# A change to a kernel

A Trainium2 kernel in raw Bass. Each change is traced through the code before it is run; then its result is given, and at the end why.

## The inputs

From the reference program:

~~~python
D_MODEL = 1024
BATCH = 1
SEQ = 512
DEPTH = 2
HEAD_DIM = 64
A_HEADS = 8
A_KV_HEADS = 2
A_GROUP = A_HEADS // A_KV_HEADS
A_WINDOW = 128
A_BLOCK = 128
A_BAND_BLOCKS = 3
B_HEADS = 8
GRID_W = 64
B_MAX_ROWS = 8
B_WIN_C = 16
B_QBLOCK_C = 16
B_KBAND_C = 32
FFN_HIDDEN = -(-8 * D_MODEL // (3 * 256)) * 256
ROPE_THETA = 10000.0
EPS = 1e-6
NEG = -1e30
A_Q_W = A_HEADS * HEAD_DIM
A_KV_W = A_KV_HEADS * HEAD_DIM
B_W = B_HEADS * HEAD_DIM
IN_WIDTHS = [A_Q_W, A_KV_W, A_KV_W, B_W, B_W, B_W, D_MODEL, D_MODEL]
IN_COLS = sum(IN_WIDTHS)
IN_SPLITS = np.cumsum(IN_WIDTHS)[:-1].tolist()
RET_HEADS = 4
RET_HEAD_DIM = 128
RET_WIDTH = RET_HEADS * RET_HEAD_DIM
RET_CHUNK = 128
ROPE_BASE = 10000.0
HGRN_HEADS = 4
HGRN_HEAD_DIM = 128
HGRN_WIDTH = HGRN_HEADS * HGRN_HEAD_DIM
HGRN_CHUNK = 32
CONV_WIDTH = 512
CONV_KERNEL = 31
N_BRANCH = 3
D_FF = 2816
FFN_CONV_KERNEL = 3
ALPHA = (2.0 * DEPTH) ** 0.25
BETA = (8.0 * DEPTH) ** -0.25
LN_EPS = 1e-5
D_IN = sum(IN_SEGMENTS)
def setup_inputs(seed=0):
    out = dict(first_inputs(seed))
    for name, value in second_inputs(seed + 1).items():
        if name != "x":
            out[name + "_2"] = value
    return out
def setup_inputs(seed=0):
    import zlib
    import numpy as np
    out = dict(_drawn_inputs(seed))
    spreads = {}
    factors = {'attn_norm_g': 2.806,
     'q_norm_a': 8.0,
     'k_norm_a': 8.0,
     'sink_a': 8.0,
     'q_norm_b': 6.513,
     'k_norm_b': 6.383,
     'conv_ln_g_2': 2.845,
     'conv_ln_b_2': 2.936}
    for name, (base, spread) in spreads.items():
        noise = np.random.default_rng([zlib.crc32(name.encode()), seed]).standard_normal(out[name].shape)
        drawn = base * np.exp(spread * noise) if base else spread * noise
        out[name] = __import__('jax').numpy.asarray(drawn.astype(out[name].dtype))
    for name, factor in factors.items():
        out[name] = (out[name] * factor).astype(out[name].dtype)
    return out
~~~

## The kernel

This version passes the check below. Parts that the changes do not touch are left out, as marked.

~~~python
import numpy as np
import concourse.bass as bass
from concourse import mybir
P = 128
SEQ = 512
TT = SEQ // P
D = 1024
DC = D // P
DEPTH = 2
PANEL = 2048
RAW_SLOTS = 2
SPLIT_SLOTS = 2
EPS1 = 1e-6
EPS2 = 1e-5
NEG = -1e30
ALPHA = (2.0 * DEPTH) ** 0.25
FFN_CHUNKS = 22
FFN_PARTS = ((0, 8), (8, 8), (16, 6))
A_HEADS = 8
REL_ROW, REL_ROWS, REL_PAD = 31, 15, 16
CONV_K = 31
LEVELS = (1, 2, 4, 8, 16, 32, 64)
# ... lines 23 to 25 left out
ALU = mybir.AluOpType
ACT = mybir.ActivationFunctionType
# ... lines 28 to 30 left out
def offsets(widths):
    out, at = {}, 0
    for k, w in widths.items():
        out[k] = at
        at += w
    return out, at
# ... lines 37 to 40 left out
    def __init__(self, sems, known):
        self.sems, self.known = sems, known
        self.count, self.found = {e: 0 for e in sems}, {}
    def mark(self, eng, *names):
        self.count[eng] += 1
        for name in names:
            assert name not in self.found, name
            self.found[name] = (eng, self.count[eng])
        return self.sems[eng], 1
    def after(self, *name):
        if self.known is None:
            return self.sems["pe"], 1
        eng, count = self.known[name]
        return self.sems[eng], count
class Ring:
    def __init__(self, n, first=0):
        self.n, self.first, self.i, self.owner, self.slot, self.prev = n, first, 0, {}, {}, {}
    def take(self, name):
        s = self.first + self.i % self.n
        self.i += 1
        assert name not in self.slot, name
        self.slot[name], self.prev[name] = s, self.owner.get(s)
        self.owner[s] = name
class Schedule:
    def __init__(self):
        self.items, self.loads, self.splits = [], [], []
        self.wide, self.small, self.long = Ring(3, 0), Ring(4, 3), Ring(1, 7)
        self.tmp = {}
        self.last_use = {}
        self.planned = []
        self.panels = 0
    def add(self, *item):
        self.items.append(item)
    def split_ahead(self, upto):
        while len(self.splits) < min(upto, len(self.planned)):
            src, words = self.planned[len(self.splits)]
            self.splits.append(self.panels)
            self.panels += 1
            self.loads.append(("w", src, words, len(self.splits) - 1))
            self.add("split", len(self.splits) - 1, words)
    def bias(self, l, h):
        self.loads.append(("bias", (l, h), 0, None))
    def raw(self, src, name):
        self.loads.append(("ada", src, PANEL, name))
        self.panels += 1
        return self.panels - 1
    def product(self, n, nk, width, cols, rhs, k_outer=False, gap=None):
        self.split_ahead(n + SPLIT_SLOTS)
        for _, job in cols:
# ... lines 90 to 102 left out
        for i, (cc, job) in enumerate(cols):
            for k0 in range(0, nk, 4):
                def piece(i=i, cc=cc, job=job, k0=k0):
                    if i == 0 and k0 == 0:
                        self.split_ahead(n + SPLIT_SLOTS)
                    if k0 == 0:
                        self.wide.take(job)
                    self.add("mm", n, width, [(k, cc, job) for k in range(k0, min(nk, k0 + 4))], nk, rhs)
                    if then and k0 + 4 >= nk:
                        then(job)
                yield piece
    def temp(self, ring, n, name):
        self.tmp.setdefault(ring, Ring(n)).take(name)
    def bank(self, job):
        return next(r.slot[job] for r in (self.wide, self.small, self.long) if job in r.slot)
    def before(self, name):
        return next(r.prev[name] for r in (self.wide, self.small, self.long, *self.tmp.values()) if name in r.slot)
def plan_panels(s, per_layer, narrow):
    for l in range(DEPTH):
        for i in range(per_layer):
            s.planned.append((l * per_layer + i, narrow.get(i, PANEL)))
PANELS1, PANELS2, ADA_PANELS = 63, 76, 24
NARROW_WORDS = FFN_PARTS[-1][1] * 256
PROJ_WORDS = 4 * 256
def rms_sum(s, l, w, c):
    if c == 0:
        s.small.take(("ss", l, w))
    s.temp("sq", 2, ("sq", l, w, c))
    s.add("ssq", l, w, c)
def rms_apply(s, l, w):
    s.temp("rs", 2, ("rs", l, w))
    s.add("rstd", l, w)
    for k in range(DC):
        s.temp("hf", 2, ("hf", l, w, k))
        s.add("h", l, w, k)
# ... lines 138 to 147 left out
        def evacuate(c):
            if c == 5 or c >= 14:
                s.temp("vf", 2, ("vf", l, c))
            else:
                s.temp("sq", 2, ("sq", l, c))
                s.temp("qn", 4, ("qn", l, c))
            s.add("evz", l, c)
# ... lines 155 to 183 left out
        def gap(pieces=1):
            for _ in range(pieces):
                if todo:
                    todo.pop(0)()
        def ada_panel():
            if ada[0] < ADA_PANELS:
                job = ("ada", l, ada[0])
                idx = s.raw(l * ADA_PANELS + ada[0], job)
                s.wide.take(job)
                s.add("ada", l, ada[0], idx)
                s.add("evada", l, ada[0])
                ada[0] += 1
        lag = []
        for p in range(3, 9):
            def then(job):
                evacuate(job[2])
                lag.append(job[2])
                if len(lag) > 2:
                    finish(lag.pop(0))
# ... lines 203 to 257 left out
    def gated(job):
        s.temp("sg", 2, ("sg", l, br, job[3]))
        s.add("evgate", l, br, job[3])
    def mixed(job):
        c = job[3]
        if br == 0:
            s.temp("ym", 8, ("ym", l, c))
        else:
            s.temp("mt", 2, ("mt", l, br, c))
        s.add("evmix", l, br, c)
# ... lines 268 to 297 left out
def out_stages(s, n, l, summed):
    for p in range(4):
        s.product(n, 8, 256, [(j, ("out", l, 2 * p + j)) for j in range(2)], ("M", l), k_outer=(p == 0))
        n += 1
        for c in (2 * p, 2 * p + 1):
            s.add("evout", l, c)
        for c in (2 * p - 2, 2 * p - 1):
            if c >= 0:
                summed(c)
    summed(6)
    summed(7)
    return n
# ... lines 310 to 373 left out
        def gap():
            if conv:
                run(conv.pop(0))
            if chain:
                run(chain.pop(0))
        def finish(branch, h):
            while any(it[2:4] == (branch, h) for it in chain):
                run(chain.pop(0))
# ... lines 382 to 428 left out
def mean_sum(s, l, w, c):
    if c == 0:
        s.small.take(("mn", l, w))
    s.add("lnsum", l, w, c)
def layer_norm_stages(s, l, w, after):
    s.small.take(("ss", l, w))
    for k in range(DC):
        s.temp("sq", 2, ("sq", l, w, k))
        s.add("lnc", l, w, k)
    s.temp("rs", 2, ("rs", l, w))
    s.add("rstd", l, w)
    for k in range(DC):
        s.add("lnx", l, w, k)
        if after:
            s.temp("hf", 2, ("hf", *after, k))
            s.add("h", *after, k)
def psum_banks(nc, tag):
    return [nc.psum_tensor(f"bank{b}_{tag}", [P, 512], F32) for b in range(8)]
class Map:
    def __init__(self, nc, tag, at, end):
        self.nc, self.tag, self.at, self.end = nc, tag, at, end
    def put(self, name, shape, dtype=F32):
        words = int(np.prod(shape[1:]))
        t = self.nc.alloc_sbuf_tensor_at(f"{name}_{self.tag}", shape, dtype, offset=self.at)
        self.at += (words * 4 + 31) // 32 * 32
        assert self.at <= self.end, (name, self.at, self.end)
        return t
    def region(self, nbytes):
        r = Map(self.nc, self.tag, self.at, self.at + nbytes)
        self.at += nbytes
        assert self.at <= self.end, (self.at, self.end)
        return r
    def again(self, start, end):
        return Map(self.nc, self.tag, start, end)
def perm_out(ap):
    return ap.rearrange("p (c r) -> p r c", r=8)
def token_tiles(t):
    if t == 0:
        return (1, 0), 384
    if t == TT - 1:
        return (3, 2), 0
    return (t - 1, t, t + 1), 128
SC_AT = (0, 256, 640, 1024)
class Common:
    def __init__(self, nc, tag, s, steps, keep, mem, landed):
        self.nc, self.tag, self.s, self.steps, self.keep, self.landed = nc, tag, s, steps, keep, landed
        self.raw = [mem.put(f"raw{i}", [P, PANEL]) for i in range(RAW_SLOTS)]
        self.whi = [mem.put(f"whi{i}", [P, PANEL], R32) for i in range(SPLIT_SLOTS)]
        self.wlo = [mem.put(f"wlo{i}", [P, PANEL], R32) for i in range(SPLIT_SLOTS)]
        self.Hhi = mem.put("Hhi", [P, DC, SEQ], R32)
        self.Hlo = mem.put("Hlo", [P, DC, SEQ], R32)
    def reuse(self, eng, name):
        prev = self.s.before(name)
        if prev is not None:
            eng.wait_ge(*self.steps.after("free", prev))
    def wait_landed(self, eng, i):
        eng.wait_ge(self.landed[i % RAW_SLOTS], 16 * (i // RAW_SLOTS + 1))
    def load_panels(self, sp, weights, ada, load_bias=None):
        panels = []
        for kind, src, words, who in self.s.loads:
            if kind == "bias":
                load_bias(*src)
                continue
# ... lines 492 to 498 left out
    def split_hi(self, act, n, words):
        i = self.s.splits[n]
        self.wait_landed(act, i)
        if n >= SPLIT_SLOTS:
            act.wait_ge(*self.steps.after(*self.s.last_use[n - SPLIT_SLOTS]))
        self.nc.scalar.activation(self.whi[n % SPLIT_SLOTS][:, 0:words], self.raw[i % RAW_SLOTS][:, 0:words],
                                  ACT.Copy).then_inc(*self.steps.mark("act", ("whi", n)))
    def split_lo(self, dve, n, words):
        i = self.s.splits[n]
        dve.wait_ge(*self.steps.after("whi", n))
        self.nc.vector.tensor_tensor(self.wlo[n % SPLIT_SLOTS][:, 0:words], self.raw[i % RAW_SLOTS][:, 0:words],
                                     self.whi[n % SPLIT_SLOTS][:, 0:words].bitcast(F32),
                                     ALU.subtract).then_inc(*self.steps.mark("dve", ("wlo", n)))
    def products(self, pe, seen, n, width, pieces, nk, rhs):
        slot = n % SPLIT_SLOTS
        whi = self.whi[slot][:, 0:PANEL].rearrange("p (k n) -> p k n", n=width)
        wlo = self.wlo[slot][:, 0:PANEL].rearrange("p (k n) -> p k n", n=width)
        if ("w", n) not in seen:
            seen.add(("w", n))
            pe.wait_ge(*self.steps.after("whi", n))
            pe.wait_ge(*self.steps.after("wlo", n))
        for k, cc, job in pieces:
            xhi, xlo, ready = self.operand(rhs, k)
            if k == 0:
                self.reuse(pe, job)
            if ready not in seen:
                seen.add(ready)
                pe.wait_ge(*self.steps.after(*ready))
# ... lines 527 to 533 left out
    def operand(self, rhs, k):
        if rhs[0] == "H":
            return self.Hhi[:, k], self.Hlo[:, k], ("h",) + rhs[1:] + (k,)
        if rhs[0] == "Y":
            c = 4 * rhs[2] + k
            return self.Uhi[:, c], self.Ulo[:, c], ("y", rhs[1], c, "split")
        if rhs[0] == "M":
            return self.Mhi[:, k], self.Mlo[:, k], ("m", rhs[1], k)
        return self.Uhi[:, k], self.Ulo[:, k], ("u", rhs[1], FFN_PARTS[rhs[2]][0] + k)
    def out_of(self, job):
        return self.bank[self.s.bank(job)]
    def slot(self, ring, name):
        return self.s.tmp[ring].slot[name]
    def root(self, act, dve, job, rs, scale, eps):
        nc, steps = self.nc, self.steps
        tile = self.rs[self.slot("rs", rs)][:]
        if act is not None:
            self.reuse(act, rs)
            act.wait_ge(*steps.after(*job))
            nc.scalar.activation(tile, self.out_of(job)[:], ACT.Sqrt, bias=self.keep.eps[eps][:, 0:1],
                                 scale=scale).then_inc(*steps.mark("act", ("root",) + rs, ("free", job)))
        if dve is not None:
            dve.wait_ge(*steps.after("root", *rs))
            nc.vector.reciprocal(tile, tile).then_inc(*steps.mark("dve", ("recip",) + rs))
        return tile
def gate_stage(k, act, l, br, c):
    s, steps = k.s, k.steps
    job, sg = ("gate", l, br, c), ("sg", l, br, c)
    act.wait_ge(*steps.after(*job))
    k.reuse(act, sg)
    k.nc.scalar.activation(k.sg[k.slot("sg", sg)][:], k.out_of(job)[:], ACT.Sigmoid)\
        .then_inc(*steps.mark("act", sg, ("free", job)))
def mix_stage(k, eng, which, l, br, last, c):
    nc, steps = k.nc, k.steps
    job, sg, ym, mt = ("yp", l, br, c), ("sg", l, br, c), ("ym", l, c), ("mt", l, br, c)
# ... lines 569 to 586 left out
def split_stage(k, eng, which, src, hi, lo, ready, name, frees):
    nc, steps = k.nc, k.steps
    if which == "act":
        eng.wait_ge(*steps.after(*ready))
        nc.scalar.activation(hi, src, ACT.Copy).then_inc(*steps.mark("act", ("hi",) + name))
    if which == "pool":
        eng.wait_ge(*steps.after("hi", *name))
        nc.gpsimd.tensor_tensor(lo, src, hi.bitcast(F32), ALU.subtract)\
            .then_inc(*steps.mark("pool", name, ("free", frees)))
def build_tables(nc, dve, act, steps, name, pos_i, inv, tmp, cos, sin, known_pos):
    TWO_PI = 2.0 * np.pi
# ... lines 598 to 600 left out
    MAGIC = 12582912.0
    ang, n, r = tmp
    if dve is not None:
        dve.wait_ge(*known_pos)
        nc.vector.tensor_copy(n, pos_i).then_inc(*steps.mark("dve", (name, "pos")))
# ... lines 606 to 637 left out
    def __init__(self, nc, mem):
        self.X = mem.put("X", [P, DC, SEQ])
        self.mod = mem.put("mod", [P, DEPTH, 48])
        self.ident = mem.put("ident", [P, P])
        self.ones = mem.put("ones", [P, P])
        self.eps = {EPS1: mem.put("eps1", [P, 1]), EPS2: mem.put("eps2", [P, 1])}
def rms_square(k, act, l, w, c):
    steps = k.steps
    sq = ("sq", l, w, c)
    k.reuse(act, sq)
    if l > 0 or w == "ffn":
        act.wait_ge(*steps.after("x", l, w, c))
    k.nc.scalar.activation(k.sq[k.slot("sq", sq)][:], k.keep.X[:, c], ACT.Square).then_inc(*steps.mark("act", sq))
def square_sum(k, pe, l, w, c):
    steps = k.steps
    sq, job = ("sq", l, w, c), ("ss", l, w)
    if c == 0:
        k.reuse(pe, job)
    pe.wait_ge(*steps.after(*sq))
    names = [("free", sq)] + ([job] if c == DC - 1 else [])
    k.nc.tensor.matmul(k.out_of(job)[:], k.keep.ones[:], k.sq[k.slot("sq", sq)][:], start=(c == 0), stop=(c == DC - 1),
                       skip_group_check=True).then_inc(*steps.mark("pe", *names))
def block_one(nc, io, known, banks=None):
    from contextlib import ExitStack
    s = schedule_one()
    with ExitStack() as ctx:
        def sem(name):
            return ctx.enter_context(nc.semaphore(name + "_1"))
        sems = {e: sem(e + "_steps") for e in ("pe", "act", "dve", "pool")}
        steps = Steps(sems, known)
# ... lines 668 to 671 left out
        keep = io["keep"]
# ... lines 673 to 686 left out
        QA, KD, VA = mem.put("QA", [P, 4, SEQ]), mem.put("KD", [P, 2, SEQ]), mem.put("VA", [P, TT, P])
# ... lines 688 to 691 left out
        QB, KB, VB = mem.put("QB", [P, 4, SEQ]), mem.put("KB", [P, 4, SEQ]), mem.put("VB", [P, TT, 4 * P])
# ... lines 693 to 698 left out
        def shared(name, start, count):
            m = mem.again(start, start + count * SEQ * 4)
            return [m.put(f"{name}{i}", [P, SEQ]) for i in range(count)]
# ... lines 702 to 705 left out
        k.rs = shared("rs", bm_at, 2)
# ... lines 707 to 715 left out
        after, mark, slot, reuse = steps.after, steps.mark, k.slot, k.reuse
        X = keep.X
# ... lines 718 to 722 left out
        def vcol(l, name, c=0):
            j = V1[name] + c
            return vec[:, l, j:j + 1]
        def ktile(t):
            return slice(t * P, (t + 1) * P)
        def evacuate_pt(eng, l, h, t):
            n = len(token_tiles(t)[0]) * P
            name = ("pt", l, h, t)
            eng.wait_ge(*after("tp", l, h, t))
            reuse(eng, name)
            dst, src = pt[slot("pt", name)][:, 0:n], k.out_of(("tp", l, h, t))[:, 0:n]
            if t % 2 == 1:
                nc.scalar.activation(dst, src, ACT.Copy).then_inc(*mark("act", name, ("free", ("tp", l, h, t))))
            else:
                nc.vector.tensor_copy(dst, src).then_inc(*mark("dve", name, ("free", ("tp", l, h, t))))
        block = ctx.enter_context(nc.Block())
        @block.sync
        def _(sp):
            def load_bias(l, h):
                reuse(sp, ("bias", l, h))
                base = REL_PAD + (l * 8 + h - A_HEADS) * REL_ROWS * REL_ROW + 7 * REL_ROW - 16
                for r in range(8):
                    src = bass.AP(tensor=d["rel"].tensor, offset=base - REL_ROW * r,
                                  ap=[[1, 16], [REL_ROW, 8], [1, 48]])
                    sp.dma_start(rel[h % 2][r:P:8], src).then_inc(bias_landed[h % 2], 16)
            for dst, src in ((X[:], d["x"]), (keep.ones[:], d["ones"]), (vec[:], d["vec1"]),
                             (keep.eps[EPS1][:], d["eps1"])):
                sp.dma_start(dst, src).then_inc(const_landed, 16)
            k.load_panels(sp, d["w1"], d["wada"], load_bias)
# ... lines 752 to 782 left out
        def _(act):
            rest = ((keep.ident[:], d["ident"]), (bd64[:], d["bd64"]), (rot64[:], d["rot64"]), (condr[:], d["c"]),
                    (bada[:], d["bada"]), (maskA[:], d["maskA"]), (maskB[:], d["maskB"]), (invt[:], d["inv64"]),
                    (keep.eps[EPS2][:], d["eps2"]), (pos_i[:], d["pos1"].partition_broadcast(P)))
            assert len(rest) == NREST
            for dst, src in rest:
                act.dma_start(dst, src).then_inc(rest_landed, 16)
            act.wait_ge(const_landed, 16 * NCONST1)
            for kind, *a in s.items:
                if kind == "tables":
                    act.wait_ge(rest_landed, 16 * NREST)
                    nc.scalar.activation(cond[:], condr[:], ACT.Sigmoid).then_inc(*mark("act", ("condsig",)))
                    build_tables(nc, None, act, steps, "tab1", None, None, [t[:] for t in tab_tmp], cos[:], sin[:], None)
                elif kind == "split":
                    k.split_hi(act, *a)
                elif kind == "ssq":
                    rms_square(k, act, *a)
                elif kind == "rstd":
                    l, w = a
                    k.root(act, None, ("ss", l, w), ("rs", l, w), 1.0 / D, EPS1)
                elif kind == "h":
                    l, w, c = a
                    split_stage(k, act, "act", hf[slot("hf", ("hf", l, w, c))][:], k.Hhi[:, c], k.Hlo[:, c],
                                ("hf", l, w, c), ("h", l, w, c), None)
                elif kind == "evz":
                    l, c = a
                    z = k.out_of(("z", l, c))[:]
                    act.wait_ge(*after("z", l, c))
                    if c == 5 or c >= 14:
# ... lines 812 to 822 left out
                        g = vcol(l, "q_a")
                    elif c == 4:
                        g = vcol(l, "k_a")
                    else:
                        g = vcol(l, "q_b" if c < 10 else "k_b")
                    nc.scalar.activation(qn[slot("qn", ("qn", l, c))][:], z, ACT.Identity, scale=g)\
                        .then_inc(*mark("act", ("qn", l, c), ("free", ("z", l, c))))
                elif kind == "ss":
                    l, c = a
                    k.root(act, None, ("ss", l, c), ("rs", l, c), 1.0 / 64, EPS1)
                elif kind == "soft":
                    l, h = a
                    act.wait_ge(*after("nm", l, h))
                    if h >= 2:
                        act.wait_ge(*after("rec", l, h - 2))
                    if h < A_HEADS:
                        nc.scalar.activation(es[:, h % 2], nm[:, h % 2], ACT.Exp, bias=vcol(l, "sink", h))\
                            .then_inc(*mark("act", ("es", l, h)))
                    for t in range(TT):
                        n = len(token_tiles(t)[0]) * P
                        p = sc[slot("sc", ("sc", l, h))][:, SC_AT[t]:SC_AT[t] + n]
                        nc.scalar.activation(p, p, ACT.Exp, bias=nm[:, h % 2, t:t + 1],
                                             accum_out=den[:, h % 2, t:t + 1]).then_inc(*mark("act", ("exp", l, h, t)))
                elif kind == "tp" and a[2] % 2 == 1:
# ... lines 847 to 872 left out
        def _(dve):
            dve.wait_ge(const_landed, 16 * NCONST1)
            for kind, *a in s.items:
                if kind == "tables":
                    build_tables(nc, dve, None, steps, "tab1", pos_i[:], invt[:, 0:1], [t[:] for t in tab_tmp], cos[:],
                                 sin[:], (rest_landed, 16 * NREST))
                    dve.wait_ge(*after("condsig"))
                    nc.vector.tensor_tensor(cond[:], cond[:], condr[:], ALU.mult).then_inc(*mark("dve", ("cond",)))
                elif kind == "split":
                    k.split_lo(dve, *a)
                elif kind == "rstd":
                    l, w = a
                    k.root(None, dve, ("ss", l, w), ("rs", l, w), 1.0 / D, EPS1)
                elif kind == "h":
                    l, w, c = a
                    reuse(dve, ("hf", l, w, c))
                    if c == 0:
                        dve.wait_ge(*after("recip", "rs", l, w))
                    names = [("hf", l, w, c)] + ([("free", ("rs", l, w))] if c == DC - 1 else [])
                    nc.vector.scalar_tensor_tensor(
                        out=hf[slot("hf", ("hf", l, w, c))][:], in0=X[:, c],
                        scalar=vcol(l, "attn_g" if w == "attn" else "ffn_g", c),
                        in1=k.rs[slot("rs", ("rs", l, w))][:], op0=ALU.mult, op1=ALU.mult).then_inc(*mark("dve", *names))
                elif kind == "ss":
                    l, c = a
                    k.root(None, dve, ("ss", l, c), ("rs", l, c), 1.0 / 64, EPS1)
                elif kind == "scale":
                    l, c = a
                    dst = (QB if c < 10 else KB)[:, (c - 6) % 4]
                    dve.wait_ge(*after("recip", "rs", l, c))
                    r3 = "p (r c) -> p r c"
                    nc.vector.tensor_tensor(perm_out(dst), qn[slot("qn", ("qn", l, c))][:].rearrange(r3, r=8),
                                            k.rs[slot("rs", ("rs", l, c))][:].rearrange(r3, r=8), ALU.mult)\
                        .then_inc(*mark("dve", ("qk", l, c), ("free", ("qn", l, c)), ("free", ("rs", l, c))))
                elif kind == "rope":
# ... lines 908 to 911 left out
                    reuse(dve, ("t2", l, c))
                    dve.wait_ge(*after("rot", l, c))
                    nc.vector.tensor_tensor(v, k.out_of(("rot", l, c))[:], sin[:], ALU.mult)\
                        .then_inc(*mark("dve", ("t2", l, c), ("free", ("rot", l, c))))
                    dve.wait_ge(*after("t1", l, c))
                    dve.wait_ge(*after("t2", l, c))
                    nc.vector.tensor_tensor(v, u, v, ALU.add)\
                        .then_inc(*mark("dve", ("t12", l, c), ("free", ("t1", l, c)), ("free", ("qn", l, c))))
                    dve.wait_ge(*after("t12", l, c))
                    if c < 4:
                        nc.vector.tensor_tensor(QA[:, c], v, r, ALU.mult)\
                            .then_inc(*mark("dve", ("qk", l, c), ("free", ("rs", l, c)), ("free", ("t2", l, c))))
                    else:
                        for i, (g, half) in enumerate(((0, 0), (0, 1), (1, 0), (1, 1))):
                            src = slice(64 * g, 64 * g + 64)
                            names = [("qk", l, c), ("free", ("rs", l, c)), ("free", ("t2", l, c))] if i == 3 else [("kd", l, i)]
                            nc.vector.tensor_tensor(KD[64 * half:64 * half + 64, g], v[src], r[src], ALU.mult)\
                                .then_inc(*mark("dve", *names))
                elif kind == "vt":
# ... lines 931 to 933 left out
                    nc.vector.tensor_copy(dst, k.out_of(("vt", l, c))[:].rearrange("p (t n) -> p t n", t=TT))\
                        .then_inc(*mark("dve", ("v", l, c), ("free", ("vt", l, c))))
                elif kind == "bias":
                    l, h = a
                    b = bm[slot("bm", ("bm", l, h))]
                    dve.wait_ge(bias_landed[h % 2], 16 * 8 * (l * 4 + (h - A_HEADS) // 2 + 1))
                    reuse(dve, ("bm", l, h))
                    for i, (lo, nk, at) in enumerate(((0, 48, P), (16, 16, 0), (16, 16, 4 * P))):
                        names = [("bm", l, h), ("free", ("bias", l, h))] if i == 2 else [("bmp", l, h, i)]
                        v3 = "p (c r) -> p c r"
                        nc.vector.scalar_tensor_tensor(
# ... lines 945 to 974 left out
                elif kind == "soft2":
# ... lines 976 to 979 left out
                    if h < A_HEADS:
# ... lines 981 to 983 left out
                        dve.wait_ge(*after("den", l, h))
                    nc.vector.reciprocal(rec[:, h % 2], den[:, h % 2]).then_inc(*mark("dve", ("rec", l, h)))
                elif kind == "tp" and a[2] % 2 == 0:
                    evacuate_pt(dve, *a)
# ... lines 988 to 1037 left out
        def _(pe):
            pe.wait_ge(const_landed, 16 * NCONST1)
            seen = set()
            for kind, *a in s.items:
# ... lines 1042 to 1047 left out
                elif kind == "ss":
# ... lines 1049 to 1051 left out
                    nc.tensor.matmul(k.out_of(("ss", l, c))[:], bd64[:], k.sq[slot("sq", ("sq", l, c))][:],
                                     start=True, stop=True).then_inc(*mark("pe", ("ss", l, c), ("free", ("sq", l, c))))
                elif kind == "rope":
                    l, c = a
# ... lines 1056 to 1122 left out
def block_two(nc, io, known):
    from contextlib import ExitStack
    s = schedule_two()
    with ExitStack() as ctx:
        def sem(name):
            return ctx.enter_context(nc.semaphore(name + "_2"))
        sems = {e: sem(e + "_steps") for e in ("pe", "act", "dve", "pool")}
        steps = Steps(sems, known)
        landed = [sem(f"panel_landed{i}") for i in range(RAW_SLOTS)]
        const_landed, table_landed, out_landed = sem("const_landed"), sem("table_landed"), sem("out_landed")
        mem, keep, d, end = io["mem"]("b2"), io["keep"], io["dram"], io["end"]
# ... lines 1134 to 1148 left out
        RQ, RK, VV, GG = ([mem.put(f"{n}{i}", [P, SEQ]) for i in range(2)] for n in ("RQ", "RK", "VV", "GG"))
        FT = [mem.put(f"FT{i}", [P, SEQ]) for i in range(2)]
        AT = mem.put("AT", [P, 1280])
        ON = mem.put("ON", [P, SEQ])
# ... lines 1153 to 1155 left out
        k.rs = [mem.put(f"rs{i}", [P, SEQ]) for i in range(2)]
# ... lines 1157 to 1162 left out
        TL = mem.again(um.at - SEQ * 4, um.at).put("TL", [P, SEQ])
        hf = [mem.again(ulow + i * SEQ * 4, ulow + (i + 1) * SEQ * 4).put(f"hf{i}", [P, SEQ]) for i in range(2)]
        PAD = CONV_K - 1
# ... lines 1166 to 1179 left out
        after, mark, slot, reuse = steps.after, steps.mark, k.slot, k.reuse
# ... lines 1181 to 1184 left out
        def buf(name):
            return ring[name[0]][slot(name[0], name)][:]
        def vcol(l, name, c=0):
            j = V2[name] + c
            return vec[:, l, j:j + 1]
        def modcol(l, j):
            return keep.mod[:, l, j:j + 1]
        def tile(t, n=1):
            return slice(t * P, (t + n) * P)
        def halves(ap, L):
            return ap.rearrange("p (b two l) -> p b two l", two=2, l=L)
# ... lines 1196 to 1199 left out
        def totals(l, h, L):
            return buf(("FT", l, "h", h)) if L == 1 else TL[:, tl_at[L]:tl_at[L] + SEQ // L]
        def at_col(j):
            return (0, 512, 896, 1152)[j]
        block = ctx.enter_context(nc.Block())
        @block.sync
        def _(sp):
            loads = [(rot128[:], d["rot128"]), (vec[:], d["vec2"]), (invt[:], d["inv128"]),
                     (pos_i[:], d["pos2"].partition_broadcast(P)), (decay[:], d["decay"])]
            assert len(loads) == NCONST2
            for dst, src in loads:
                sp.dma_start(dst, src).then_inc(const_landed, 16)
            k.load_panels(sp, d["w2"], None)
            for c in range(DC):
                sp.wait_ge(*after("xn", DEPTH - 1, "ffn", c))
                sp.dma_start(d["out"][:, c], X[:, c]).then_inc(out_landed, 16)
            sp.wait_ge(out_landed, 16 * DC)
        @block.gpsimd
        def _(pool):
            for kind, *a in s.items:
# ... lines 1220 to 1230 left out
                elif kind == "rrot":
# ... lines 1232 to 1236 left out
                    ng.tensor_tensor(buf(("t1", l, b, h, t)), buf(("qf", l, t, h)), cos[:], ALU.mult)\
                        .then_inc(*mark("pool", ("t1", l, b, h, t)))
                elif kind == "oss":
                    l, b, h = a
                    c = h + (4 if b == "h" else 0)
# ... lines 1242 to 1255 left out
        def _(act):
            act.wait_ge(const_landed, 16 * NCONST2)
            act.wait_ge(*after("lbdiff"))
            act_e.activation(lb[:, 1], lb[:, 1], ACT.Sigmoid).then_inc(*mark("act", ("lb1",)))
            act_e.activation(oml[:, 1], oml[:, 1], ACT.Sigmoid, scale=-1.0).then_inc(*mark("act", ("oml1",)))
            build_tables(nc, None, act, steps, "tab2", None, None, [t[:] for t in tab_tmp], cos[:], sin[:], None)
            for kind, *a in s.items:
# ... lines 1263 to 1268 left out
                elif kind == "evp":
# ... lines 1270 to 1279 left out
                    else:
# ... lines 1281 to 1283 left out
                        if t == "gf":
                            reuse(act, ("st", l, "gk", i))
                            act_e.activation(buf(("st", l, "gk", i)), z, ACT.Sigmoid, scale=-1.0)\
                                .then_inc(*mark("act", ("st", l, "gk", i), ("free", job)))
                elif kind in ("rpv", "hpv"):
# ... lines 1289 to 1297 left out
                            .then_inc(*mark("act", ("sq", l, b, h), ("free", job)))
                elif kind == "omean":
                    l, b, h = a
                    act.wait_ge(*after("oc", l, b, h))
                    reuse(act, ("sq", l, b, h))
                    act_e.activation(buf(("sq", l, b, h)), ON[:], ACT.Square).then_inc(*mark("act", ("sq", l, b, h)))
                elif kind == "oss":
                    l, b, h = a
                    c = h + (4 if b == "h" else 0)
                    k.root(act, None, ("oss", l, b, h), ("rs", l, b, h), 1.0 / P, EPS2)
                    split_stage(k, act, "act", ON[:], k.Uhi[:, c], k.Ulo[:, c], ("on3", l, b, h),
                                ("y", l, c, "split"), None)
                elif kind == "css":
                    l = a[0]
                    for c in range(4):
                        act.wait_ge(*after("cc", l, c))
                        reuse(act, ("sq", l, "c", c))
                        act_e.activation(buf(("sq", l, "c", c)), acc[:, c], ACT.Square)\
                            .then_inc(*mark("act", ("sq", l, "c", c)))
                    k.root(act, None, ("css", l), ("rs", l), 1.0 / SEQ, EPS2)
                elif kind == "cfin":
                    l, c = a
                    act.wait_ge(*after("cf2", l, c))
                    reuse(act, ("st", l, "cfin", c))
                    act_e.activation(buf(("st", l, "cfin", c)), acc[:, c], ACT.Sigmoid)\
                        .then_inc(*mark("act", ("st", l, "cfin", c)))
                    split_stage(k, act, "act", acc[:, c], k.Uhi[:, 8 + c], k.Ulo[:, 8 + c], ("cf3", l, c),
                                ("y", l, 8 + c, "split"), None)
                elif kind == "evgate":
# ... lines 1327 to 1330 left out
                elif kind == "evmix":
                    mix_stage(k, act, "act", a[0], a[1], 2, a[2])
                elif kind == "lnc":
                    l, w, c = a
                    reuse(act, ("sq", l, w, c))
                    act.wait_ge(*after("xc", l, w, c))
                    act_e.activation(buf(("sq", l, w, c)), X[:, c], ACT.Square).then_inc(*mark("act", ("sq", l, w, c)))
                elif kind == "rstd":
                    l, w = a
                    k.root(act, None, ("ss", l, w), ("rs", l, w), 1.0 / D, EPS2)
                elif kind == "evfg" or kind == "evfu":
                    l, c = a[0], a[-1]
                    job, dst, ch = (("fg", l, c), ("fa", l, c), c) if kind == "evfg" else (("fu", l, c), ("fw", l, c), 22 + c)
                    act.wait_ge(*after(*job))
                    reuse(act, dst)
                    act_e.activation(buf(dst), k.out_of(job)[:], ACT.Identity, bias=vcol(l, "fconv_b", ch),
                                     scale=vcol(l, "fconv_w", 3 * ch + 2)).then_inc(*mark("act", dst))
                    if kind == "evfg":
                        act.wait_ge(*after("ft", l, "fa", c, 0))
# ... lines 1350 to 1356 left out
        def _(dve):
# ... lines 1358 to 1367 left out
            for kind, *a in s.items:
# ... lines 1369 to 1422 left out
                                nv.scalar_tensor_tensor(out=acc[:, c], in0=src, scalar=w, in1=acc[:, c], op0=ALU.mult,
                                                        op1=ALU.add).then_inc(*mark("dve", ("cv", l, c, tap)))
                elif kind == "cmean":
                    l = a[0]
                    dve.wait_ge(*after("cmean", l))
                    for c in range(4):
                        names = [("cc", l, c)] + ([("free", ("cmean", l))] if c == 3 else [])
                        nv.scalar_tensor_tensor(out=acc[:, c], in0=k.out_of(("cmean", l))[:], scalar=-1.0 / SEQ,
                                                in1=acc[:, c], op0=ALU.mult, op1=ALU.add).then_inc(*mark("dve", *names))
                elif kind == "css":
                    k.root(None, dve, ("css", a[0]), ("rs", a[0]), 1.0 / SEQ, EPS2)
                elif kind == "cfin":
                    l, c = a
                    dve.wait_ge(*after("recip", "rs", l))
                    names = [("cf1", l, c)] + ([("free", ("rs", l))] if c == 3 else [])
                    nv.tensor_tensor(acc[:, c], acc[:, c], buf(("rs", l)), ALU.mult).then_inc(*mark("dve", *names))
                    dve.wait_ge(*after("cf1", l, c))
                    nv.tensor_scalar(acc[:, c], acc[:, c], vcol(l, "conv_g", c), vcol(l, "conv_beta", c), ALU.mult, ALU.add)\
                        .then_inc(*mark("dve", ("cf2", l, c)))
                    dve.wait_ge(*after("st", l, "cfin", c))
# ... lines 1443 to 1483 left out
                elif kind == "oss":
                    l, b, h = a
                    rs = ("rs", l, b, h)
                    if b == "h":
                        dve.wait_ge(*after("on", l, b, h))
                    dve.wait_ge(*after("GG", l, b, h))
                    dve.wait_ge(*after("oss", l, b, h))
                    nv.scalar_tensor_tensor(out=ON[:], in0=ON[:], scalar=vcol(l, "ret_g" if b == "r" else "hgrn_g", h),
                                            in1=buf(("GG", l, b, h)), op0=ALU.mult, op1=ALU.mult)\
                        .then_inc(*mark("dve", ("on2", l, b, h), ("free", ("GG", l, b, h))))
                    k.root(None, dve, ("oss", l, b, h), rs, 1.0 / P, EPS2)
                    dve.wait_ge(*after("on2", l, b, h))
                    dve.wait_ge(*after("recip", *rs))
                    nv.tensor_tensor(ON[:], ON[:], buf(rs), ALU.mult)\
                        .then_inc(*mark("dve", ("on3", l, b, h), ("free", rs)))
                elif kind == "level" or kind == "cross":
                    l, b, h, i = a
                    job = (kind, l, b, h, i)
                    q, kk = buf(("RQ", l, b, h)), buf(("RK", l, b, h))
                    out = k.out_of(job)[:]
                    dve.wait_ge(*after(*job))
                    if kind == "level" and i == 0:
                        reuse(dve, ("at", l, b, h))
                        v = "p (t n) -> p t n"
                        nv.tensor_tensor(AT[:, 0:SEQ].rearrange(v, t=TT), out.rearrange(v, t=TT),
                                         keep.ident[:].unsqueeze(1).to_broadcast([P, TT, P]), ALU.mult)\
                            .then_inc(*mark("dve", ("al", l, h, 0), ("free", job)))
                        dve.wait_ge(*after("FT", l, b, h))
                        nv.tensor_tensor(q, q, buf(("FT", l, b, h)), ALU.mult).then_inc(*mark("dve", ("lv", l, h, 1)))
                        continue
                    if kind == "level":
                        L = LEVELS[i - 1]
# ... lines 1516 to 1523 left out
                    else:
                        L = (128, 256)[i]
# ... lines 1526 to 1564 left out
                        .then_inc(*mark("dve", ("x", l, w, c) if last else ("xp", l, part, c), ("free", job)))
                elif kind == "lnc":
                    l, w, c = a
                    job = ("mn", l, w)
                    if c == 0:
                        dve.wait_ge(*after(*job))
                    names = [("xc", l, w, c)] + ([("free", job)] if c == DC - 1 else [])
                    nv.scalar_tensor_tensor(out=X[:, c], in0=k.out_of(job)[:], scalar=-1.0 / D, in1=X[:, c],
                                            op0=ALU.mult, op1=ALU.add).then_inc(*mark("dve", *names))
                elif kind == "rstd":
                    l, w = a
                    k.root(None, dve, ("ss", l, w), ("rs", l, w), 1.0 / D, EPS2)
                elif kind == "lnx":
                    l, w, c = a
                    ln = "ln1" if w == "mix" else "ln2"
                    if c == 0:
                        dve.wait_ge(*after("recip", "rs", l, w))
                    names = [("xr", l, w, c)] + ([("free", ("rs", l, w))] if c == DC - 1 else [])
                    nv.tensor_tensor(X[:, c], X[:, c], buf(("rs", l, w)), ALU.mult).then_inc(*mark("dve", *names))
                    dve.wait_ge(*after("xr", l, w, c))
                    nv.tensor_scalar(X[:, c], X[:, c], vcol(l, ln + "_g", c), vcol(l, ln + "_b", c), ALU.mult, ALU.add)\
# ... lines 1586 to 1608 left out
        def _(pe):
            pe.wait_ge(const_landed, 16 * NCONST2)
            seen = set()
            for kind, *a in s.items:
# ... lines 1613 to 1621 left out
                elif kind == "vt2":
# ... lines 1623 to 1626 left out
                    for t in range(TT):
                        mm = nt.transpose(k.out_of(job)[:, tile(t)], buf(v)[:, tile(t)], keep.ident[:])
                    mm.then_inc(*mark("pe", job, ("free", v)))
                elif kind == "rscore":
# ... lines 1631 to 1635 left out
                    names = [job] + ([("free", ("RQ", l, b, h)), ("free", ("RK", l, b, h))] if j == TT - 1 else [])
                    nt.matmul(k.out_of(job)[:, 0:SEQ - j * P], buf(("RK", l, b, h))[:, tile(j)],
                              buf(("RQ", l, b, h))[:, j * P:SEQ], start=True, stop=True).then_inc(*mark("pe", *names))
                elif kind == "rpv":
# ... lines 1640 to 1647 left out
                elif kind == "omean":
                    l, b, h = a
                    reuse(pe, job)
                    pe.wait_ge(*after("on", l, b, h))
                    nt.matmul(k.out_of(job)[:], keep.ones[:], ON[:], start=True, stop=True).then_inc(*mark("pe", job))
                elif kind == "oss":
                    l, b, h = a
# ... lines 1655 to 1723 left out
def constants():
# ... lines 1725 to 1727 left out
    def rotation(half):
        m = np.zeros((P, P), np.float32)
        for p in range(P):
            if p % (2 * half) < half:
                m[p + half, p] = -1.0
            else:
                m[p - half, p] = 1.0
        return m
    def inv(half):
        f = np.power(np.float32(10000.0), -np.arange(half, dtype=np.float32) / np.float32(half)).astype(np.float32)
        return np.tile(f, P // half)[:, None].copy()
# ... lines 1739 to 1755 left out
def panel(w, rows, cols):
    nk, width = (rows[1] - rows[0]) // P, P * len(cols)
    part = w[rows[0]:rows[1]].reshape(nk, P, -1, P)[:, :, list(cols)]
    out = np.zeros((P, PANEL), np.float32)
    out[:, 0:nk * width] = part.transpose(1, 0, 2, 3).reshape(P, nk * width)
    return out
def columns(v):
    return np.ascontiguousarray(v.reshape(-1, P).T)
def ffn_panels(gate_cols, up_cols, gate, up, down, out):
    for u0, nu in FFN_PARTS:
        for j in range(nu // 2):
            cs = (u0 + 2 * j, u0 + 2 * j + 1)
            out.append(panel(gate, (0, D), [c + gate_cols for c in cs]))
            out.append(panel(up, (0, D), [c + up_cols for c in cs]))
        for p in range(4):
            out.append(panel(down, (u0 * P, (u0 + nu) * P), (2 * p, 2 * p + 1)))
# ... lines 1772 to 1795 left out
    def both(v):
        return np.concatenate([v, v])[:, None]
# ... lines 1798 to 1816 left out
def declare(nc, arrays):
    d = {name: nc.dram_tensor(f"in_{name}", v.shape, mybir.dt.from_np(v.dtype), kind="ExternalInput").ap()
         for name, v in arrays.items()}
    d["out"] = nc.dram_tensor("out", (P, DC, SEQ), F32, kind="ExternalOutput").ap()
    return d
def program(nc, arrays, known):
    d = declare(nc, arrays)
    start, end = 16512, 229344
    low = Map(nc, "keep", start, end)
    keep = Keep(nc, low)
    io = dict(dram=d, keep=keep, end=end, mem=lambda tag: Map(nc, tag, low.at, end))
    found1 = block_one(nc, io, known and known[0])
    found2 = block_two(nc, io, known and known[1])
    return found1, found2
def kernel(**inputs):
    import concourse.bacc as bacc
    from concourse.bass_utils import run_bass_kernel_spmd as run
    arrays = lay_out(inputs)
    def new():
        return bacc.Bacc("TRN2", target_bir_lowering=False, num_devices=1)
    known = program(new(), arrays, None)
    nc = new()
    program(nc, arrays, known)
    r = run(nc, [{f"in_{name}": v for name, v in arrays.items()}], core_ids=[0])
    out = r.results[0]["out"]
    return out.transpose(1, 0, 2).reshape(D, SEQ).T[None]
~~~

## The check

Each version is built for the chip and then run in the instruction-level simulator with its race detector on. The run must end, and the outputs must be finite and agree with the reference within bounds. A version can fail by a data race, a semaphore race, a deadlock, NaN or inf, wrong values, a read of memory that it has not written, or a refusal by the build. The simulator fills memory that was never written with NaN and refuses most reads of bytes that still belong to an earlier tile.

## Change 1, to the kernel above

~~~diff
--- before.py
+++ after.py
@@ -544,18 +544,15 @@
         return self.bank[self.s.bank(job)]
     def slot(self, ring, name):
         return self.s.tmp[ring].slot[name]
-    def root(self, act, dve, job, rs, scale, eps):
+    def inv_root(self, act, job, rs, scale, eps):
         nc, steps = self.nc, self.steps
         tile = self.rs[self.slot("rs", rs)][:]
-        if act is not None:
-            self.reuse(act, rs)
-            act.wait_ge(*steps.after(*job))
-            nc.scalar.activation(tile, self.out_of(job)[:], ACT.Sqrt, bias=self.keep.eps[eps][:, 0:1],
-                                 scale=scale).then_inc(*steps.mark("act", ("root",) + rs, ("free", job)))
-        if dve is not None:
-            dve.wait_ge(*steps.after("root", *rs))
-            nc.vector.reciprocal(tile, tile).then_inc(*steps.mark("dve", ("recip",) + rs))
-        return tile
+        self.reuse(act, rs)
+        act.wait_ge(*steps.after(*job))
+        nc.scalar.activation(tile, self.out_of(job)[:], ACT.Ln, bias=self.keep.eps[eps][:, 0:1],
+                             scale=scale).then_inc(*steps.mark("act", ("log",) + rs, ("free", job)))
+        act.wait_ge(*steps.after("log", *rs))
+        nc.scalar.activation(tile, tile, ACT.Exp, scale=-0.5).then_inc(*steps.mark("act", ("recip",) + rs))
 def gate_stage(k, act, l, br, c):
     s, steps = k.s, k.steps
     job, sg = ("gate", l, br, c), ("sg", l, br, c)
@@ -799,7 +796,7 @@
                     rms_square(k, act, *a)
                 elif kind == "rstd":
                     l, w = a
-                    k.root(act, None, ("ss", l, w), ("rs", l, w), 1.0 / D, EPS1)
+                    k.inv_root(act, ("ss", l, w), ("rs", l, w), 1.0 / D, EPS1)
                 elif kind == "h":
                     l, w, c = a
                     split_stage(k, act, "act", hf[slot("hf", ("hf", l, w, c))][:], k.Hhi[:, c], k.Hlo[:, c],
@@ -829,7 +826,7 @@
                         .then_inc(*mark("act", ("qn", l, c), ("free", ("z", l, c))))
                 elif kind == "ss":
                     l, c = a
-                    k.root(act, None, ("ss", l, c), ("rs", l, c), 1.0 / 64, EPS1)
+                    k.inv_root(act, ("ss", l, c), ("rs", l, c), 1.0 / 64, EPS1)
                 elif kind == "soft":
                     l, h = a
                     act.wait_ge(*after("nm", l, h))
@@ -880,9 +877,6 @@
                     nc.vector.tensor_tensor(cond[:], cond[:], condr[:], ALU.mult).then_inc(*mark("dve", ("cond",)))
                 elif kind == "split":
                     k.split_lo(dve, *a)
-                elif kind == "rstd":
-                    l, w = a
-                    k.root(None, dve, ("ss", l, w), ("rs", l, w), 1.0 / D, EPS1)
                 elif kind == "h":
                     l, w, c = a
                     reuse(dve, ("hf", l, w, c))
@@ -893,9 +887,6 @@
                         out=hf[slot("hf", ("hf", l, w, c))][:], in0=X[:, c],
                         scalar=vcol(l, "attn_g" if w == "attn" else "ffn_g", c),
                         in1=k.rs[slot("rs", ("rs", l, w))][:], op0=ALU.mult, op1=ALU.mult).then_inc(*mark("dve", *names))
-                elif kind == "ss":
-                    l, c = a
-                    k.root(None, dve, ("ss", l, c), ("rs", l, c), 1.0 / 64, EPS1)
                 elif kind == "scale":
                     l, c = a
                     dst = (QB if c < 10 else KB)[:, (c - 6) % 4]
@@ -1304,7 +1295,7 @@
                 elif kind == "oss":
                     l, b, h = a
                     c = h + (4 if b == "h" else 0)
-                    k.root(act, None, ("oss", l, b, h), ("rs", l, b, h), 1.0 / P, EPS2)
+                    k.inv_root(act, ("oss", l, b, h), ("rs", l, b, h), 1.0 / P, EPS2)
                     split_stage(k, act, "act", ON[:], k.Uhi[:, c], k.Ulo[:, c], ("on3", l, b, h),
                                 ("y", l, c, "split"), None)
                 elif kind == "css":
@@ -1314,7 +1305,7 @@
                         reuse(act, ("sq", l, "c", c))
                         act_e.activation(buf(("sq", l, "c", c)), acc[:, c], ACT.Square)\
                             .then_inc(*mark("act", ("sq", l, "c", c)))
-                    k.root(act, None, ("css", l), ("rs", l), 1.0 / SEQ, EPS2)
+                    k.inv_root(act, ("css", l), ("rs", l), 1.0 / SEQ, EPS2)
                 elif kind == "cfin":
                     l, c = a
                     act.wait_ge(*after("cf2", l, c))
@@ -1337,7 +1328,7 @@
                     act_e.activation(buf(("sq", l, w, c)), X[:, c], ACT.Square).then_inc(*mark("act", ("sq", l, w, c)))
                 elif kind == "rstd":
                     l, w = a
-                    k.root(act, None, ("ss", l, w), ("rs", l, w), 1.0 / D, EPS2)
+                    k.inv_root(act, ("ss", l, w), ("rs", l, w), 1.0 / D, EPS2)
                 elif kind == "evfg" or kind == "evfu":
                     l, c = a[0], a[-1]
                     job, dst, ch = (("fg", l, c), ("fa", l, c), c) if kind == "evfg" else (("fu", l, c), ("fw", l, c), 22 + c)
@@ -1429,8 +1420,6 @@
                         names = [("cc", l, c)] + ([("free", ("cmean", l))] if c == 3 else [])
                         nv.scalar_tensor_tensor(out=acc[:, c], in0=k.out_of(("cmean", l))[:], scalar=-1.0 / SEQ,
                                                 in1=acc[:, c], op0=ALU.mult, op1=ALU.add).then_inc(*mark("dve", *names))
-                elif kind == "css":
-                    k.root(None, dve, ("css", a[0]), ("rs", a[0]), 1.0 / SEQ, EPS2)
                 elif kind == "cfin":
                     l, c = a
                     dve.wait_ge(*after("recip", "rs", l))
@@ -1491,7 +1480,6 @@
                     nv.scalar_tensor_tensor(out=ON[:], in0=ON[:], scalar=vcol(l, "ret_g" if b == "r" else "hgrn_g", h),
                                             in1=buf(("GG", l, b, h)), op0=ALU.mult, op1=ALU.mult)\
                         .then_inc(*mark("dve", ("on2", l, b, h), ("free", ("GG", l, b, h))))
-                    k.root(None, dve, ("oss", l, b, h), rs, 1.0 / P, EPS2)
                     dve.wait_ge(*after("on2", l, b, h))
                     dve.wait_ge(*after("recip", *rs))
                     nv.tensor_tensor(ON[:], ON[:], buf(rs), ALU.mult)\
@@ -1571,9 +1559,6 @@
                     names = [("xc", l, w, c)] + ([("free", job)] if c == DC - 1 else [])
                     nv.scalar_tensor_tensor(out=X[:, c], in0=k.out_of(job)[:], scalar=-1.0 / D, in1=X[:, c],
                                             op0=ALU.mult, op1=ALU.add).then_inc(*mark("dve", *names))
-                elif kind == "rstd":
-                    l, w = a
-                    k.root(None, dve, ("ss", l, w), ("rs", l, w), 1.0 / D, EPS2)
                 elif kind == "lnx":
                     l, w, c = a
                     ln = "ln1" if w == "mix" else "ln2"
~~~

### Trace

1. The diff, in order.
- `root` becomes `inv_root`. ScalarE writes `Ln` of the PSUM job bank into the `rs` tile and marks `("log",)+rs` and `("free", job)`. It then waits for that step and writes `Exp` at scale -0.5 in place, marking `("recip",)+rs`. The VectorE `reciprocal` goes.
- Block one, act: the `rstd` and `ss` calls change.
- Block one, dve: the `rstd` and `ss` branches are removed.
- Block two, act: the `oss`, `css` and `rstd` calls change.
- Block two, dve: the `css` and `rstd` branches and the call inside `oss` are removed.
- No shape, ring, PSUM bank or SBUF size changes.

2. Arithmetic. The old value was 1/sqrt(scale·v + eps). The new one is exp(-0.5·ln(scale·v + eps)), the same function. ScalarE computes `func(scale * in + bias)`, so the eps column still enters before the logarithm. Can the logarithm receive zero or a negative number? The jobs are sums of squares made by `ones` or by `bd64`, and eps is 1e-6 or 1e-5. The least argument is about 1e-6: ln is -13.8, halved and negated 6.9, exp about 1000. At a mean square of 1 the result is 1. All finite.

3. Precision. The Trainium skill's ScalarE page measures `exp` as off by up to 165 ULP in [1,2), about 2e-5 relative. `Ln` has no figure in the Trainium skill. An absolute error e in the logarithm becomes e/2 relative, and |ln| stays below roughly 14 at the low end, so fp32 rounding adds about 1e-6. The tile multiplies activations, and q and k before softmax. Attention logits enlarged by the norm factors of 8 could magnify 2e-5 into something near 1e-3 for large scores. The old Sqrt had a table error of the same kind, up to 58 ULP. The check's bound is not printed, so a small chance of wrong values remains.

4. Operand rules. `Ln` reads PSUM fp32 and writes SBUF fp32, with the [P,1] bias that the Sqrt used. `Exp` reads and writes the same SBUF tile elementwise, and `Exp` on one buffer in place already occurs in `soft`. A float negative scale also occurs: `ACT.Sigmoid, scale=-1.0`. EPS1 arrives under `const_landed` in block one, before ScalarE passes `16 * NCONST1`. EPS2 arrives under `rest_landed`, which block one's `tables` waits for, and it is first used in block two. Both constants are written before use. ScalarE has both functions, and the set `natural_log_exp_and_others` holds them together.

5. The first pair on ScalarE. Take `rs = ("rs",0,"attn")`. `reuse` finds no previous owner. ScalarE waits for `("ss",0,"attn")`, marked by the eighth matmul (`c == DC - 1`). `Ln` is step N and `Exp` is step N+1. Does Exp read before Ln has landed? `act.wait_ge(*steps.after("log", *rs))` waits for act >= N, and only ScalarE instructions raise that semaphore, in FIFO order. That closes the RAW and the WAW. PE may retake the bank at step N, and Exp never reads the bank.

6. Names and counts. `("root",...)` becomes `("log",...)`, and its only printed reader was the removed wait. `("recip",...)` is marked once per rs tile, now by act. `after` returns `self.sems[eng], count` from the dry pass, so each printed `after("recip",...)` now waits on the act semaphore. Removed dve marks move later dve counts, and the dry pass recomputes them. No double name appears: block two's keys are ("rs",l,b,h), ("rs",l) and ("rs",l,w).

7. Consumers of `recip`, block one. `h` waits at c=0. At c=3 and c=7 the same queue has already seen that act value, and c=7 marks `("free", rs)`. `scale` waits for recip, then reads.

8. `rope` is the delicate consumer. It reads `r` in `QA[:, c], v, r`. The printed waits before that read are that of `reuse` for `t2`, then `rot` (PE), `t1`, `t2` and `t12`. Formerly the reciprocal was an earlier dve step, so the wait for dve >= t12 covered it as well. Now an explicit wait on the act step is needed, because `rot` comes from PE and does not imply the Exp. Four lines at the head of the branch are left out; they hold the unpacking of `u`, `v`, `r` and may hold a recip wait. The printed lines neither show the wait nor exclude it. For comparison, `scale` waits for recip explicitly, and `oss` waits for `on2` and then `recip` even where one dve count implied the other. This place stays open, as a possible data race.

9. Reuse of rs tiles. For c<4 the final multiply marks `("free", ("rs", l, c))`. For c=4 the marks ride on i=3, the last of four VectorE pieces, so earlier pieces have completed at that count. `scale` marks it too. With two slots the third owner waits for the first owner's free in `reuse(act, rs)`, before `Ln`. Exp follows Ln, so it has the same protection.

10. Shared memory in block one: `k.rs = shared("rs", bm_at, 2)` lies at `bm_at`. Does the later owner of those bytes see a new writer? A VectorE `bm` write that follows VectorE reads of rs follows the Exp too, provided those reads waited for recip. That again rests on step 8 for rope tiles; for the others the printed wait closes it. ScalarE's Sqrt already wrote here, so Ln adds no earlier writer.

11. Block two `oss`. VectorE waits for the `oss` job, whose PE matmul consumed the square of ON, then rewrites ON as `on2`. ScalarE meanwhile does Ln and Exp, neither touching ON. VectorE waits for `on2` and `recip`, writes `on3`, and frees rs. ScalarE's split waits for `on3` only after issuing Exp, so no cycle forms: Exp needs the job and the old rs release, neither of which needs this `on3`.

12. `css`/`cfin`. The ScalarE squares read `acc[:, 0..3]` before the root is issued, and PE's css product depends on them. At c=0, `dve.wait_ge(*after("recip", "rs", l))` precedes the in-place write of acc. c=2 and c=3 repeat the wait, and c=3 frees rs. The removed dve branch held only the root wait and the reciprocal, and the printed recip wait implies the log step too.

13. `lnc`/`rstd`/`lnx`. The squares of X precede the ss matmuls, the log and the exp. `lnx` at c=0 waits for recip before overwriting X, which covers c=1..7; c=7 frees rs. The removed `root` wait is subsumed.

14. Cycles elsewhere: ScalarE gains only a wait on its own earlier step, and VectorE loses a wait. Semaphores still have one incrementing engine each.

15. Weighing. Every printed producer and consumer closes. The riskiest new access is VectorE's read of `r` in `rope`, now a cross-engine read whose closing line, if present, is among those left out. The same reads in `scale`, `oss`, `cfin`, `lnx` and `h` are closed by `after("recip", ...)`. A race at rope ranks first among possible failures, then precision. The explicit wait style at the other consumers makes a pass the likelier forecast.

Verdict before the run: it passes the check (chance of passing: 76 in 100).

### Result

The version read memory that it had not written, or went out of bounds.

~~~text
RuntimeError: Attempt to read data for sbuf tensor rs1_b1_107 (id: 64) accessed memory that's uninitialized
~~~

## Trying a fix

Step 8 found this fault. The message's `rs1_b1` is block one's slot 1 of the `rs` ring, which the first `ss` tile takes after `("rs",0,"attn")` took slot 0. In `rope`, VectorE likely reads it as `r` before `Ln` or `Exp` writes it, so the wait belongs there.

~~~diff
--- before.py
+++ after.py
@@ -910,4 +910,5 @@
                         .then_inc(*mark("dve", ("t12", l, c), ("free", ("t1", l, c)), ("free", ("qn", l, c))))
                     dve.wait_ge(*after("t12", l, c))
+                    dve.wait_ge(*after("recip", "rs", l, c))
                     if c < 4:
                         nc.vector.tensor_tensor(QA[:, c], v, r, ALU.mult)\
~~~

The wait precedes both reads of `r`, for `c < 4` and for the four `KD` pieces, so `Exp` has landed in each. It adds no step and no bytes. A cycle is unlikely: `Exp` needs only the `ss` job and an older tile's release, and the old reciprocal stood before this read as well. What remains is another left-out reader that relied on VectorE order, and the accuracy of `Ln` with `Exp`, which the first failure may have hidden. Chance of passing: 87 in 100.

The patched version passed the check.

The run confirms that the wait in `rope` was the one order missing for this check, and that no second fault was hidden behind it; the patched version was not run on a chip. The head of the `rope` branch and the order in which `rs` slots are taken are not printed. That `r` was the tile in the message, and that no left-out wait covered it, is therefore inferred; the pass with this one added wait bears it out. The patch cures the fault. The change stays whole, and VectorE gives up only the freedom to start the last multiply before `Exp` ends. The other printed readers of `rs` tiles already wait for `recip`.

## Why change 1 failed

A wait covers the steps up to its count on that semaphore and whatever those steps were themselves ordered after, and nothing printed before the read of `r` was ordered after the `Exp`. Before the change the reciprocal was an earlier dve step, so `dve.wait_ge(*after("t12", l, c))` asked for a higher count on that same semaphore and covered it too. The Trainium skill's overview says that engines run in parallel and synchronise only through semaphores, so a chip could be harmed as well, multiplying by stale bytes or by the unfinished logarithm (not run).

The trace in hindsight. Step 8 found the place and saw that `rot` does not imply the `Exp`. It then left the question open on the chance of a wait at the head of the branch, and step 15 turned the explicit waits of other consumers into a forecast of a pass. Its sentence "Every printed producer and consumer closes" was false, because the printed read of `r` in `rope` had no printed wait that closed it. The printed code gave evidence against a left-out wait: the old dve order made one needless in `rope`, `t12` already stood directly before the read, and the diff adds no wait anywhere on VectorE.

The kind of failure also went unexamined. On the first use of a slot such a read, if it comes before the producer's write, can meet memory never written, which the check reports as a read of uninitialized memory, not as a race.

Step 14, "VectorE loses a wait", named no consequence, although the lost wait on `root` tied VectorE to ScalarE's `rs` write. Step 10 made the shared memory depend on step 8 and likewise left it unresolved; the wait in the patched version settles both.

To carry over. When the producer of a tile moves to another engine, list every reader on the old engine and require that each is ordered after the new engine's step: by a wait on that step, by such a wait earlier in the same queue, or by a wait on another step that is itself ordered after it. A reader formerly covered only by a later count on its own engine's semaphore can lose its protection without any edit near it.
